# A change to a kernel

A Trainium2 kernel in raw Bass. Each change is traced through the code before it is run; then its result is given, and at the end why.

## The inputs

From the reference program:

~~~python
D_MODEL = 1024
BATCH = 1
SEQ = 512
DEPTH = 2
MEM_LEN = 256
D_POOL = D_MODEL // 2
POOL_WINDOWS = (2, 4, 8, 16)
N_POOL_GROUPS = len(POOL_WINDOWS)
POOL_GROUP_DIM = D_POOL // N_POOL_GROUPS
D_SG = D_MODEL // 2
N_SG_HEADS = 4
SG_HEAD_DIM = D_SG // N_SG_HEADS
CHUNK = 128
D_CONV = D_MODEL
CONV_WIDTH = 3
N_XHEADS = 4
XHEAD_DIM = D_MODEL // N_XHEADS
N_GROUPS = 4
EXPERTS_PER_GROUP = 8
N_EXPERTS = N_GROUPS * EXPERTS_PER_GROUP
TOP_K_INNER = 2
D_EXPERT = 512
DISPATCH_BLOCK = 128
N_EVEN = (DEPTH + 1) // 2
N_ODD = DEPTH // 2
ALPHA = (2.0 * DEPTH) ** 0.25
BETA = (8.0 * DEPTH) ** -0.25
LN_EPS = 1e-5
kernel_name = "hybrid_pool_sgate_shortconv_hmoe_deepnorm"
_drawn_inputs = setup_inputs
def setup_inputs(seed: int = 0) -> dict:
    key = jax.random.key(seed)
    ks = iter(jax.random.split(key, 40))
    f32 = jnp.float32
    D = D_MODEL
    def nrm(shape, scale):
        return jax.random.normal(next(ks), shape, f32) * scale
    d_in_even = D_POOL + 2 * D_SG
    return {
        "x": nrm((BATCH, SEQ, D), 1.0),
        "mem": nrm((BATCH, MEM_LEN, D), 1.0),
        "w_in_even": nrm((N_EVEN, D, d_in_even), D ** -0.5),
        "w_pool": nrm((N_EVEN, N_POOL_GROUPS, POOL_GROUP_DIM, POOL_GROUP_DIM), POOL_GROUP_DIM ** -0.5),
        "pool_scale": 1.0 + nrm((N_EVEN, D_POOL), 0.1),
        "ln_v_g": 1.0 + nrm((N_EVEN, D_SG), 0.02),
        "ln_v_b": nrm((N_EVEN, D_SG), 0.02),
        "w_spatial": nrm((N_EVEN, N_SG_HEADS, CHUNK, CHUNK), CHUNK ** -0.5),
        "b_spatial": 1.0 + nrm((N_EVEN, N_SG_HEADS, CHUNK), 0.1),
        "w_out_even": nrm((N_EVEN, D_POOL + D_SG, D), (D_POOL + D_SG) ** -0.5 * BETA),
        "w_in_odd": nrm((N_ODD, D, 3 * D_CONV), D ** -0.5),
        "conv_w": nrm((N_ODD, D_CONV, CONV_WIDTH), CONV_WIDTH ** -0.5),
        "conv_b": nrm((N_ODD, D_CONV), 0.02),
        "w_out_odd": nrm((N_ODD, D_CONV, D), D_CONV ** -0.5 * BETA),
        "wq_x": nrm((DEPTH, D, D), D ** -0.5),
        "wk_x": nrm((DEPTH, D, D), D ** -0.5),
        "wv_x": nrm((DEPTH, D, D), D ** -0.5 * BETA),
        "wo_x": nrm((DEPTH, D, D), D ** -0.5 * BETA),
        "ln_g": 1.0 + nrm((DEPTH, 3, D), 0.02),
        "ln_b": nrm((DEPTH, 3, D), 0.02),
        "wr_group": nrm((DEPTH, D, N_GROUPS), D ** -0.5),
        "br_group": nrm((DEPTH, N_GROUPS), 0.01),
        "wr_expert": nrm((DEPTH, N_GROUPS, D, EXPERTS_PER_GROUP), D ** -0.5),
        "br_expert": nrm((DEPTH, N_GROUPS, EXPERTS_PER_GROUP), 0.01),
        "w1": nrm((DEPTH, N_EXPERTS, D, D_EXPERT), D ** -0.5),
        "w3": nrm((DEPTH, N_EXPERTS, D, D_EXPERT), D ** -0.5),
        "w2": nrm((DEPTH, N_EXPERTS, D_EXPERT, D), D_EXPERT ** -0.5 * BETA),
    }
def setup_inputs(seed=0):
    import zlib
    import numpy as np
    out = dict(_drawn_inputs(seed))
    spreads = {}
    factors = {'ln_v_g': 24.374,
     'ln_v_b': 22.972,
     'conv_b': 5.206,
     'br_group': 47.615,
     'br_expert': 7.54,
     'b_spatial': 3.417}
    for name, (base, spread) in spreads.items():
        noise = np.random.default_rng([zlib.crc32(name.encode()), seed]).standard_normal(out[name].shape)
        drawn = base * np.exp(spread * noise) if base else spread * noise
        out[name] = __import__('jax').numpy.asarray(drawn.astype(out[name].dtype))
    for name, factor in factors.items():
        out[name] = (out[name] * factor).astype(out[name].dtype)
    return out
~~~

## The kernel

This version passes the check below. Parts that the changes do not touch are left out, as marked.

~~~python
from contextlib import ExitStack
import concourse.bass as bass
from concourse import mybir
F32, F32R, I32 = mybir.dt.float32, mybir.dt.float32r, mybir.dt.int32
ALU, ACT, AX = mybir.AluOpType, mybir.ActivationFunctionType, mybir.AxisListType
P = 128
D = 1024
KD = D // P
S = 512
TT = S // P
MEM = 256
MT = MEM // P
# ... lines 13 to 18 left out
EXPERTS = GROUPS * PER_GROUP
# ... lines 20 to 26 left out
PAIRS = EXPERTS // 2
# ... lines 28 to 32 left out
RING = 6
RAW = 2
SPLIT_HALVES = 2
BANKS = 8
PAIR_TILES = 6
XG0, XG1, HA, HB, TA, YA, TB, YB = range(8)
TILE_LAST = (HA, HA, HB, HB, YA, YB)
TILE_SLOT = (4, 5, 2, 3, 1, 0)
AHEAD = ((1, 0, 0, 0, 0, 0), (1, 1, 0, 0, 0, 0))
# ... lines 42 to 45 left out
def schedule():
    jobs, stream = {}, []
    count = [0]
    def job(*name):
        jobs[name] = count[0]
        count[0] += 1
        return jobs[name]
    def tile(kind, what, l, c, *last):
        stream.append((kind, (what, l, c), jobs.get(last)))
# ... lines 55 to 66 left out
        tile("whole" if l else "split", "k", l, c, "k", l, c, 1)
# ... lines 68 to 70 left out
        tile("whole" if l else "split", "v", l, c, "v", l, c, MT - 1)
# ... lines 72 to 75 left out
    def first_pair(l, js):
        for j in js:
            tile("moe", "moe", l, j)
    for l in range(DEPTH):
# ... lines 80 to 107 left out
        for c in range(2):
            for m in range(4):
                job("q", l, c, m)
            tile("split", "q", l, c, "q", l, c, 3)
        job("s", l, 0)
        job("s", l, 1)
        for j in range(8):
            if j + 2 < 8:
                job("s", l, j + 2)
            job("pt", l, j)
        for n in range(8):
            job("o", l, n)
        proj_rows(l, "wo")
        xt_jobs(3 * l + 2, [2])
        job("route", l, 2)
        if l == 0:
            k_tile(1, 0)
        xt_jobs(3 * l + 2, [3])
        job("route", l, 3)
        if l == 0:
            k_tile(1, 1)
            first_pair(l, (0, 1))
        job("rank", l)
        if l == 0:
            v_tile(1, 0)
            first_pair(l, (2, 3))
        job("table", l)
        if l == 0:
            v_tile(1, 1)
            tile("ahead", "ahead", l, 0, "route", l, TT - 1)
            first_pair(l, (4, 5))
        else:
            first_pair(l, [4])
            tile("ahead", "ahead", l, 1, "o", l, KD - 1)
            first_pair(l, (5, 0, 1, 2, 3))
            tile("ahead", "ahead", l, 0, "route", l, TT - 1)
        jobs["moe", l] = count[0]
        tile("pairs", "moe", l, None)
        count[0] += BANKS * PAIRS
        for t in range(TT):
            for c in range(2):
                job("sum", l, t, c)
        if l + 1 < DEPTH:
            xt_jobs(3 * l + 3, range(TT))
    return jobs, stream
def place_tiles(jobs, stream):
    uses, release = [0] * RING, [None] * RING
    tile_slots, splits, moe_uses = {}, {}, {}
    raws = 0
    for kind, name, last in stream:
        if kind in ("split", "whole"):
            slot = raws % RAW
            raws += 1
            free = release[slot]
            if kind == "split":
                number = len(splits)
                splits[name] = (number, last)
                release[slot] = ("split", number)
                for n in range(2):
                    release[RAW + 2 * (number % 2) + n] = ("filled", last)
            else:
                release[slot] = ("filled", last)
        elif kind == "moe":
            l, j = name[1:]
            slot = TILE_SLOT[j]
            moe_uses.setdefault(l, {})[slot] = uses[slot]
            free = release[slot]
        elif kind == "ahead":
            tile_slots[name] = (None, None, ("filled", last))
            continue
# ... lines 178 to 185 stand in the diff
    return tile_slots, splits, moe_uses
def count_highs():
    done, total = {}, 0
    for l in range(DEPTH):
        for step, n in ((("xt", 3 * l), 2 * TT), (("mix", l), TT if l else KD), (("mem", l), 0 if l else 1), (("xt", 3 * l + 1), 2 * TT), (("o", l), KD)):
            total += n
            done[step] = total
    return done
class Signals:
    def __init__(self, landed, filled, drained, gathered, silu, index_ready, stored, pool_step,
                 job0, slot_uses, ahead, runs, pair0, pairs):
        self.landed, self.filled, self.drained = landed, filled, drained
        self.gathered, self.silu, self.index_ready, self.stored = gathered, silu, index_ready, stored
        self.pool_step = pool_step
# ... lines 200 to 206 stand in the diff
        self.stored0 = self.rounds * runs
        self.step0 = (pairs + 2) * runs
    def bank(self, j):
        return (self.job0 + j) % BANKS
    def wait_filled(self, eng, j, p, before=0):
        eng.wait_ge(self.filled[self.bank(j)], (self.job0 + j) // BANKS + 1 - before + p)
    def wait_drained(self, eng, j, p, before=0):
        eng.wait_ge(self.drained[self.bank(j)], (self.job0 + j) // BANKS + 1 - before + p)
def trunk(nc, x, mem, w_in_even, w_pool, pool_scale, ln_v_g, ln_v_b, w_spatial, b_spatial,
          w_out_even, w_in_odd, conv_w, conv_b, w_out_odd, wq_x, wk_x, wv_x, wo_x,
          ln_g, ln_b, wr_group, br_group, wr_expert, br_expert, w1, w3, w2, out):
    jobs, stream = schedule()
    tile_slots, splits, moe_uses = place_tiles(jobs, stream)
    highs_done = count_highs()
    with ExitStack() as ctx:
        def sb(name, shape, dt=F32):
            return ctx.enter_context(nc.sbuf_tensor(name, shape, dt))
        def sem(name):
            return ctx.enter_context(nc.semaphore(name))
        def parts(name, at_, chunks, width):
            return nc.alloc_sbuf_tensor_at(name, [P, chunks, width], F32R, offset=at_)
        def next_at():
            return (nc.sbuf_base + 31) // 32 * 32
        ring_at = next_at()
        ring = sb("ring", [P, RING, KD * HALF])
        xs = sb("xs", [P, TT, D])
        area_x_at = next_at()
        area_x = sb("area_x", [P, 4096])
        area_a_at = next_at()
        area_a = sb("area_a", [P, 4096])
        area_b_at = next_at()
        area_b = sb("area_b", [P, 4160])
        slot_bytes = 4 * KD * HALF
        w_hi = [parts(f"w_hi{n}", ring_at + (RAW + 2 * n) * slot_bytes, KD, HALF) for n in range(2)]
        w_lo = [parts(f"w_lo{n}", ring_at + (RAW + 2 * n + 1) * slot_bytes, KD, HALF) for n in range(2)]
        mem_hi = parts("mem_hi", area_b_at, KD, MEM)
        mem_lo = parts("mem_lo", area_b_at + 4 * KD * MEM, KD, MEM)
        x_hi, x_lo = parts("x_hi", area_x_at, KD, S), parts("x_lo", area_a_at, KD, S)
        o_hi, o_lo = parts("o_hi", area_a_at, KD, S), parts("o_lo", area_b_at, KD, S)
        area_kv = sb("area_kv", [P, 4096])
        area_e = sb("area_e", [P, 2560])
        work = sb("work", [P, 2, D])
        gb = sb("gb", [P, 2, D])
        ident = sb("ident", [P, P])
        ones = sb("ones", [P, P])
        before = sb("before", [P, P])
        wr = sb("wr", [P, KD, NROUTE])
        br = sb("br", [P, NROUTE])
        stats = sb("stats", [P, 12])
        mean_var = [sb(f"mean_var{n}", [P, 2]) for n in range(2)]
        var_eps = [sb(f"var_eps{n}", [P, 1]) for n in range(2)]
        rstd = [sb(f"rstd{n}", [P, 1]) for n in range(2)]
        minus_half = sb("minus_half", [P, 1])
        pscale = sb("pscale", [P, 4])
        inv_count = sb("inv_count", [P, PAD])
        convw = sb("convw", [P, KD, 3])
        convb = sb("convb", [P, KD])
        smax = sb("smax", [P, 2, 2])
        nsmax = sb("nsmax", [P, 2, 2])
        ssum = sb("ssum", [P, 2, 2])
        srec = sb("srec", [P, 2, 2])
        iota_e = sb("iota_e", [P, EXPERTS])
        first_more = sb("first_more", [P, EXPERTS])
        iota_s = sb("iota_s", [P, SLOTS])
        number_a = sb("number_a", [P, 2 * TT])
        place = sb("place", [P, 2 * TT], I32)
        place_lo = sb("place_lo", [P, 2 * TT], I32)
        gates = sb("gates", [P, TT, 2])
        raw = sb("raw", [P, BLOCKS], I32)
        to_row = sb("to_row", [P, BLOCKS], I32)
# ... lines 277 to 281 left out
        ps = ctx.enter_context(nc.psum_tensor("ps", [P, BANKS, HALF], F32))
        tile_ahead = [area[:, :].rearrange("p (k n) -> p k n", k=KD) for area in (area_x, area_kv)]
# ... lines 284 to 319 left out
        slot = small(TT * EXPERTS).rearrange("p (t e) -> p t e", t=TT)
# ... lines 321 to 342 left out
        landed = [sem(f"slot_landed{n}") for n in range(RING)]
        filled = [sem(f"bank_filled{n}") for n in range(BANKS)]
        drained = [sem(f"bank_drained{n}") for n in range(BANKS)]
# ... lines 346 to 351 left out
        ahead_landed = [sem(f"ahead_landed{j}") for j in range(2)]
# ... lines 353 to 370 left out
        mixt_ready = sem("mixt_ready")
        chosen_ready = sem("chosen_ready")
        place_ready = sem("place_ready")
        gate_in_ready = sem("gate_in_ready")
        gate_exp_ready = sem("gate_exp_ready")
        rows_known = sem("rows_known")
        more_known = sem("more_known")
        xg_cleared = sem("xg_cleared")
        x_stored = sem("x_stored")
        y_landed = [sem(f"y_landed{t}") for t in range(TT)]
        diag_set = sem("diag_set")
        row_centred = sem("row_centred")
        out_stored = sem("out_stored")
        pool_step = sem("pool_step")
        index_seen = sem("index_seen")
        gathered = [sem(f"gathered{u}") for u in range(2)]
        silu_done = sem("silu_done")
        index_ready = [[sem(f"index_ready{u}{b}") for b in "ab"] for u in range(2)]
        stored = [[sem(f"stored{u}{b}") for b in "ab"] for u in range(2)]
        main, rest = [], []
        for l in range(DEPTH):
            main.append(Signals(landed, filled, drained, gathered, silu_done, index_ready, stored, pool_step,
                                jobs["moe", l], moe_uses[l], AHEAD[l], l, 0, PAIRS))
            m = f"more{l}"
            rest.append(Signals([sem(f"{m}_landed{n}") for n in range(RING)],
                                [sem(f"{m}_filled{n}") for n in range(BANKS)],
                                [sem(f"{m}_drained{n}") for n in range(BANKS)],
                                [sem(f"{m}_gathered{u}") for u in range(2)], sem(f"{m}_silu"),
                                [[sem(f"{m}_index{u}{b}") for b in "ab"] for u in range(2)],
                                [[sem(f"{m}_stored{u}{b}") for b in "ab"] for u in range(2)],
                                sem(f"{m}_step"), BANKS, [0] * RING, (0,) * PAIR_TILES, 0, PAIRS, MORE_PAIRS))
        def wait_filled(eng, *name):
            eng.wait_ge(filled[jobs[name] % BANKS], jobs[name] // BANKS + 1)
        def wait_drained(eng, *name):
            eng.wait_ge(drained[jobs[name] % BANKS], jobs[name] // BANKS + 1)
        def bank(*name):
            return ps[:, jobs[name] % BANKS, :]
        def is_drained(*name):
            return drained[jobs[name] % BANKS], 1
        def tile_view(slot, k):
            return ring[:, slot, 0:k * (KD * HALF // k)].rearrange("p (k n) -> p k n", k=k)
        split_chunks = KD // SPLIT_HALVES
        def split_number(what, l, c):
            return splits[what, l, c][0]
        def wait_pair_free(eng, number):
            if number >= 2:
                last = next(j for n, j in splits.values() if n == number - 2)
                eng.wait_ge(filled[last % BANKS], last // BANKS + 1)
        block = ctx.enter_context(nc.Block())
        @block.sync
        def _(sp):
            def halves(w, cols):
                return w.rearrange("(k p) n -> p k n", p=P)[:, :, cols]
            def cut(c):
                return slice(c * HALF, (c + 1) * HALF)
            source = {}
            for c, what in enumerate(("pool_a", "gate_u", "gate_v")):
                source[what, 0, 0] = halves(w_in_even[0], cut(c))
            for c in range(2):
                source["mix", 0, c] = halves(w_out_even[0], cut(c))
                source["mix", 1, c] = halves(w_out_odd[0], cut(c))
                for n, what in enumerate(("bg", "cg", "z")):
                    source[what, 1, c] = halves(w_in_odd[0], cut(2 * n + c))
                for l in range(DEPTH):
                    for what, w in (("q", wq_x), ("k", wk_x), ("v", wv_x), ("wo", wo_x)):
                        source[what, l, c] = halves(w[l], cut(c))
            def wait_free(free):
                if free and free[0] == "filled":
                    sp.wait_ge(filled[free[1] % BANKS], free[1] // BANKS + 1)
                elif free:
# ... lines 441 to 455 stand in the diff
                        sp.wait_ge(sig.stored[u][b], 16 * (sig.stored0 + sig.rounds))
            def load_outputs(l):
                wait_stored(main[l])
                for t in range(TT):
                    sp.dma_start(y_pair[t], y_dram[l].rearrange("(t p r) n -> t p (r n)", p=P, r=4)[t]).then_inc(y_landed[t], 16)
            def load_x(t):
                sp.dma_start(xs[:, t, :], x[0, t * P:(t + 1) * P, :]).then_inc(x_landed[t], 16)
            for n, (kind, name, _) in enumerate(stream):
                l = name[1]
                if n == 0:
                    load_x(0)
                    for half, signal in enumerate((half_landed, landed[tile_slots[name][0]])):
                        ks = slice(half * split_chunks, (half + 1) * split_chunks)
                        sp.dma_start(tile_view(tile_slots[name][0], KD)[:, ks, :], source[name][:, ks, :]).then_inc(signal, 16)
                    for t in range(1, TT):
                        load_x(t)
                    continue
                if n == 2:
                    sp.dma_start(mem_rows[:, :, :], mem[0].rearrange("(m p) d -> p m d", p=P)).then_inc(mem_landed, 16)
                if kind in ("split", "whole"):
                    slot, _, free = tile_slots[name]
                    wait_free(free)
                    sp.dma_start(tile_view(slot, KD), source[name]).then_inc(landed[slot], 16)
                    if name == ("cg", 1, 0):
                        load_outputs(0)
                elif kind == "moe":
                    wait_free(tile_slots[name][2])
# ... lines 483 to 494 stand in the diff
                        with sp.Fori(0, MORE_PAIRS) as i:
                            a = sp.value_load(more[0:1, bass.ds(2 * i + 1, 1)], min_val=0, max_val=EXPERTS - 1)
                            b = sp.value_load(more[0:1, bass.ds(2 * i + 2, 1)], min_val=0, max_val=EXPERTS - 1)
                            load_pair(l, rest[l], i, (a, b))
                        for j in set(TILE_LAST):
                            rest[l].wait_filled(sp, j, MORE_PAIRS - 1)
                        wait_stored(rest[l])
                    if l + 1 == DEPTH:
                        load_outputs(l)
            for t in range(TT):
                sp.wait_ge(x_ready, TT * (3 * DEPTH - 1) + t + 1)
                sp.dma_start(out[0, t * P:(t + 1) * P, :], xs[:, t, :]).then_inc(out_stored, 16)
            sp.wait_ge(out_stored, 16 * TT)
        @block.tensor
        def _(pe):
            order = [0]
            def begin(*name):
                n = jobs[name]
                assert n == order[0], name
                order[0] += 1
                if n >= BANKS:
                    pe.wait_ge(drained[n % BANKS], n // BANKS)
                return ps[:, n % BANKS, :], filled[n % BANKS]
            def weights(what, l, c):
                slot, uses, _ = tile_slots[what, l, c]
                pe.wait_ge(landed[slot], 16 * uses)
                return tile_view(slot, KD)
            known = set()
            def split_product(dst, tile, x_known, operands, w_low_last=False):
                number = split_number(*tile)
                passes = ((0, 0), (1, 0), (0, 1)) if w_low_last else ((0, 0), (0, 1), (1, 0))
                for n, (x_low, w_low) in enumerate(passes):
                    if n == 0 or x_low:
                        x_known(x_low)
                    for k in range(KD):
                        if k % split_chunks == 0 and not x_low and (number, w_low, k) not in known:
                            known.add((number, w_low, k))
                            pe.wait_ge(w_lo_set if w_low else w_hi_set, SPLIT_HALVES * number + k // split_chunks + 1)
                        stationary, moving = operands(k, x_low, w_low)
                        mm = pe.matmul(dst, stationary, moving, start=(n == 0 and k == 0),
                                       stop=(n == 2 and k == KD - 1))
                return mm
            def columns(name, tile, m, x_known):
                turn = split_number(*tile) % 2
                dst, done = begin(*name)
                split_product(dst, tile, x_known, lambda k, x_low, w_low: (
                    (w_hi, w_lo)[w_low][turn][:, k, m * P:(m + 1) * P], (x_hi, x_lo)[x_low][:, k, :])).then_inc(done, 1)
            def rows(name, tile, parts_, t, x_known, w_low_last=False):
                turn = split_number(*tile) % 2
                dst, done = begin(*name)
                split_product(dst, tile, x_known, lambda k, x_low, w_low: (
                    parts_[x_low][:, k, t * P:(t + 1) * P], (w_hi, w_lo)[w_low][turn][:, k, :]), w_low_last)\
                    .then_inc(done, 1)
            def mem_known(low):
                if ("mem", low) not in known:
                    known.add(("mem", low))
                    pe.wait_ge(mem_lo_set if low else hi_set, 1 if low else highs_done["mem", 0])
            def xt_known(site, ts=range(TT)):
                def wait(low):
                    if ("xt", site, low, ts[-1]) in known:
                        return
                    known.add(("xt", site, low, ts[-1]))
                    if not low:
                        pe.wait_ge(hi_set, highs_done["xt", site] - 2 * (TT - 1 - ts[-1]))
                    else:
                        for t in ts:
                            for g in range(2):
                                wait_drained(pe, "xt", site, t, g)
                return wait
# ... lines 564 to 664 left out
                t, hp = j // 2, j % 2
                dst, done = begin("s", l, j)
                for h in range(2):
                    for k in range(2):
                        n = 2 * (2 * hp + h) + k
                        mm = pe.matmul(dst[:, h * MEM:(h + 1) * MEM], qt[:, n, t * P:(t + 1) * P], kt[:, n, :],
                                       start=(k == 0), stop=(k == 1))
                mm.then_inc(done, 1)
            def attention(l):
                for c in range(2):
                    for m in range(4):
                        columns(("q", l, c, m), ("q", l, c), m, xt_known(3 * l + 1))
                for c in range(2):
                    for j in range(2):
                        wait_drained(pe, "k", l, c, j)
                    for m in range(4):
                        wait_drained(pe, "q", l, c, m)
                scores(l, 0)
                scores(l, 1)
                for j in range(8):
                    if j + 2 < 8:
                        scores(l, j + 2)
                    pe.wait_ge(p_ready, 8 * l + j + 1)
                    transposes(("pt", l, j), [work[:, j % 2, q * P:(q + 1) * P] for q in range(4)])
                for c in range(2):
                    for m in range(MT):
                        wait_drained(pe, "v", l, c, m)
                for j in range(8):
                    wait_drained(pe, "pt", l, j)
                for n in range(8):
                    dst, done = begin("o", l, n)
                    for m in range(MT):
                        mm = pe.matmul(dst, va[:, m, n * P:(n + 1) * P], pt[:, n // 2, m, :],
                                       start=(m == 0), stop=(m == MT - 1))
                    mm.then_inc(done, 1)
                def mixed(low, t, c):
                    if (t, c) != ROWS_ORDER[0]:
                        return
                    if not low:
                        pe.wait_ge(hi_set, highs_done["o", l])
                    else:
                        for n in range(8):
                            wait_drained(pe, "o", l, n)
                rows_both(l, "wo", (o_hi, o_lo), mixed)
            def route(l, t):
                wait_xt(3 * l + 2, [t])
                pe.wait_ge(router_landed, 16 * 5 * (l + 1))
                dst, done = begin("route", l, t)
                for k in range(KD):
                    mm = pe.matmul(dst[:, 0:NROUTE], xt[:, k, t * P:(t + 1) * P], wr[:, k, :],
                                   start=(k == 0), stop=(k == KD - 1))
                mm.then_inc(done, 1)
            def rank(l):
                pe.wait_ge(chosen_ready, l + 1)
                dst, done = begin("rank", l)
                width = (TT + 1) * EXPERTS
                pe.matmul(dst[:, 0:width], before[:, :], chosen, start=True, stop=False)
                for b in range(1, TT + 1):
                    mm = pe.matmul(dst[:, b * EXPERTS:width], ones[:, :], chosen[:, 0:width - b * EXPERTS],
                                   start=False, stop=(b == TT))
                mm.then_inc(done, 1)
            def slot_table(l):
                pe.wait_ge(place_ready, l + 1)
                dst, done = begin("table", l)
                for n in range(2 * TT):
                    mm = pe.matmul(dst[:, 0:BLOCKS], at_slot[:, n, :], at_block[:, n, :],
                                   start=(n == 0), stop=(n == 2 * TT - 1))
                mm.then_inc(done, 1)
            def pair(sig, u, i):
# ... lines 734 to 744 stand in the diff
                    return ps[:, sig.bank(j), :]
                pe.wait_ge(sig.gathered[u], 16 * (sig.gathered0 + 1 + i))
                for j in (XG0, XG1):
                    dst = bank_of(j)
                    for q in range(4):
                        k = 4 * (j - XG0) + q
                        mm = pe.transpose(dst[:, q * P:(q + 1) * P], xg[u][:, k:D:KD], ident[:, :])
                    mm.then_inc(sig.filled[sig.bank(j)], 1)
                sig.wait_drained(pe, XG0, p)
                sig.wait_drained(pe, XG1, p)
                for b, j in enumerate((HA, HB)):
                    ws = [tile(2 * b, 8), tile(2 * b + 1, 8)]
                    dst = bank_of(j)
                    for k in range(KD):
                        for half in range(2):
                            mm = pe.matmul(dst[half * SLOTS:(half + 1) * SLOTS, :],
                                           xgt[:, k, b * SLOTS:(b + 1) * SLOTS], ws[half][:, k, :],
                                           start=(k == 0), stop=(k == KD - 1))
                    mm.then_inc(sig.filled[sig.bank(j)], 1)
                for b, (jh, jt, jy) in enumerate(((HA, TA, YA), (HB, TB, YB))):
                    pe.wait_ge(ident_set, 2)
                    sig.wait_drained(pe, jh, p)
                    dst = bank_of(jt)
                    for q in range(4):
                        mm = pe.transpose(dst[:, q * SLOTS:(q + 1) * SLOTS], hid[b][:, q * P:(q + 1) * P],
                                          ident[0:SLOTS, 0:SLOTS])
                    mm.then_inc(sig.filled[sig.bank(jt)], 1)
                    w = tile(4 + b, 4)
                    sig.wait_drained(pe, jt, p)
                    dst = bank_of(jy)
                    for q in range(4):
                        for half in range(2):
                            mm = pe.matmul(dst[half * SLOTS:(half + 1) * SLOTS, :], hidt[b][:, q, :],
# ... lines 778 to 786 stand in the diff
                pe.wait_ge(more_known, l + 1)
                count = pe.value_load(more[0:1, 0:1], min_val=0, max_val=MORE_BLOCKS - 1)
                with pe.If(count > 0):
                    for j in range(BANKS):
                        main[l].wait_drained(pe, j, PAIRS - 1)
                    for n in range(BANKS):
                        pe.sem_inc(rest[l].filled[n], 1)
                        pe.sem_inc(rest[l].drained[n], 1)
                    with pe.Fori(0, rest[l].rounds) as i:
                        for u in range(2):
                            pair(rest[l], u, i)
                    for j in range(BANKS):
                        rest[l].wait_drained(pe, j, MORE_PAIRS - 1)
            def sums(l):
                pe.wait_ge(diag_set, l + 1)
                for t in range(TT):
                    for c in range(2):
                        dst, _ = begin("sum", l, t, c)
                        pe.matmul(dst, diag[:, 2 * TT, :], xs[:, t, c * HALF:(c + 1) * HALF], start=True, stop=False)
                for t in range(TT):
                    pe.wait_ge(y_landed[t], 16 * (l + 1))
                    for c in range(2):
                        n = jobs["sum", l, t, c] % BANKS
                        for e in range(2):
                            mm = pe.matmul(ps[:, n, :], diag[:, 2 * t + e, :],
                                           y_pair[t][:, e * D + c * HALF:e * D + (c + 1) * HALF], start=False, stop=(e == 1))
                        mm.then_inc(filled[n], 1)
            pe.wait_ge(ident_set, 2)
            for l in range(DEPTH):
                if l == 0:
                    even_mixer()
                else:
                    odd_mixer()
                if l == 0:
                    for c in range(2):
                        split_keys(c)
                    for c in range(2):
                        split_values(c)
                transpose_x(3 * l + 1, range(TT))
                attention(l)
                transpose_x(3 * l + 2, [2])
                route(l, 2)
                if l == 0:
                    keys(1, 0)
                transpose_x(3 * l + 2, [3])
                route(l, 3)
                if l == 0:
                    keys(1, 1)
                rank(l)
                if l == 0:
                    values(1, 0)
                slot_table(l)
                if l == 0:
                    values(1, 1)
                experts(l)
                sums(l)
                if l + 1 < DEPTH:
                    transpose_x(3 * l + 3, range(TT))
        @block.scalar
        def _(act):
            def drain(name, dst, src, func=ACT.Copy, **how):
                wait_filled(act, *name)
                act.activation(dst, src, func, **how).then_inc(*is_drained(*name))
            def high(dst, src, func=ACT.Copy, **how):
                act.activation(dst, src, func, **how).then_inc(hi_set, 1)
            def high_xt(site, ts=range(TT)):
                for t in ts:
                    for g in range(2):
                        wait_filled(act, "xt", site, t, g)
                        high(x_hi[:, 4 * g:4 * g + 4, t * P:(t + 1) * P],
# ... lines 857 to 863 left out
            def split_weights(what, l, c):
                number = split_number(what, l, c)
                slot, uses, _ = tile_slots[what, l, c]
                wait_pair_free(act, number)
                for n in range(SPLIT_HALVES):
                    if number == 0 and n == 0:
                        act.wait_ge(half_landed, 16)
                    else:
                        act.wait_ge(landed[slot], 16 * uses)
                    ks = slice(n * split_chunks, (n + 1) * split_chunks)
                    act.activation(w_hi[number % 2][:, ks, :], tile_view(slot, KD)[:, ks, :], ACT.Copy).then_inc(w_hi_set, 1)
# ... lines 875 to 957 left out
            def pair(sig, u, i):
                p = 2 * i + u
                for j in (XG0, XG1):
                    sig.wait_filled(act, j, p)
                    g = 4 * (j - XG0)
                    act.activation(xgt[:, g:g + 4, :], ps[:, sig.bank(j), :].rearrange("p (q s) -> p q s", q=4),
                                   ACT.Copy).then_inc(sig.drained[sig.bank(j)], 1)
                for b, j in enumerate((HA, HB)):
                    sig.wait_filled(act, j, p)
                    act.activation(silu_sb[b], ps[0:SLOTS, sig.bank(j), :], ACT.Silu).then_inc(sig.silu, 1)
                for b, j in enumerate((TA, TB)):
                    sig.wait_filled(act, j, p)
                    act.activation(hidt[b], ps[:, sig.bank(j), 0:4 * SLOTS].rearrange("p (q s) -> p q s", q=4),
                                   ACT.Copy).then_inc(sig.drained[sig.bank(j)], 1)
            def experts(l):
                with act.Fori(0, main[l].rounds) as i:
                    for u in range(2):
                        pair(main[l], u, i)
                act.wait_ge(more_known, l + 1)
                count = act.value_load(more[0:1, 0:1], min_val=0, max_val=MORE_BLOCKS - 1)
                with act.If(count > 0):
                    with act.Fori(0, rest[l].rounds) as i:
                        for u in range(2):
                            pair(rest[l], u, i)
# ... lines 982 to 1014 left out
        def _(dve):
# ... lines 1016 to 1045 left out
            def split_weights(what, l, c):
                number = split_number(what, l, c)
                slot, uses, _ = tile_slots[what, l, c]
                wait_pair_free(dve, number)
                for n in range(SPLIT_HALVES):
                    ks = slice(n * split_chunks, (n + 1) * split_chunks)
                    dve.wait_ge(w_hi_set, SPLIT_HALVES * number + n + 1)
                    dve.tensor_tensor(w_lo[number % 2][:, ks, :], tile_view(slot, KD)[:, ks, :],
                                      w_hi[number % 2][:, ks, :].bitcast(F32), ALU.subtract).then_inc(w_lo_set, 1)
            def layer_norm(site, residual, ahead=False, between=lambda t: None):
# ... lines 1056 to 1059 left out
                def end(t, begun):
# ... lines 1061 to 1070 left out
                    for signal, value in read[t][len(pieces):]:
                        dve.wait_ge(signal, value)
# ... lines 1073 to 1076 left out
                for t in range(1, TT):
                    if ahead:
# ... lines 1079 to 1101 left out
            def from_experts(l):
                def residual(t):
# ... lines 1104 to 1106 left out
                    for c in range(2):
                        n = jobs["sum", l, t, c]
                        read.append((drained[n % BANKS], n // BANKS + 1))
# ... lines 1110 to 1225 left out
            def router(l):
# ... lines 1227 to 1267 left out
                link(dve.scalar_tensor_tensor(out=slot, in0=rank_hi, scalar=0.0, in1=base_n.unsqueeze(1).broadcast_to(rows),
                                              op0=ALU.is_gt, op1=ALU.mult))
                link(dve.tensor_tensor(slot, slot, rank_hi, ALU.add))
                link(dve.tensor_tensor(slot, slot, iota_e[:, :].unsqueeze(1).broadcast_to(rows), ALU.add))
                link(dve.scalar_tensor_tensor(out=slot, in0=rank_i, scalar=float(SLOTS), in1=slot, op0=ALU.mult, op1=ALU.add))
                for c in range(2):
                    link(dve.tensor_tensor(cand, oh[c], slot, ALU.mult))
# ... lines 1275 to 1312 left out
            def pair(sig, u, i):
                p = 2 * i + u
                for b, j in enumerate((HA, HB)):
                    dve.wait_ge(sig.silu, sig.silu0 + 2 * p + b + 1)
                    dve.tensor_tensor(hid[b].rearrange("s (q p) -> s p q", q=4),
                                      silu_sb[b].rearrange("s (p q) -> s p q", q=4),
                                      ps[SLOTS:P, sig.bank(j), :].rearrange("s (p q) -> s p q", q=4), ALU.mult)\
                       .then_inc(sig.drained[sig.bank(j)], 1)
                for b, j in enumerate((YA, YB)):
                    dve.wait_ge(sig.index_ready[u][b], sig.index0[u] + i + 1)
                    sig.wait_filled(dve, j, p)
                    dve.tensor_copy(ysb[u][b], ps[:, sig.bank(j), :]).then_inc(sig.drained[sig.bank(j)], 1)
            def experts(l):
                with dve.Fori(0, main[l].rounds) as i:
                    for u in range(2):
                        pair(main[l], u, i)
                dve.wait_ge(more_known, l + 1)
                count = dve.value_load(more[0:1, 0:1], min_val=0, max_val=MORE_BLOCKS - 1)
                with dve.If(count > 0):
                    with dve.Fori(0, rest[l].rounds) as i:
                        for u in range(2):
                            pair(rest[l], u, i)
# ... lines 1335 to 1339 left out
            for l in range(DEPTH):
# ... lines 1341 to 1360 left out
                if l + 1 < DEPTH:
                    split_weights("cg", 1, 0)
                    layer_norm(3 * l + 2, from_experts(l), ahead=True)
                    for t in range(TT):
                        low_xt(3 * l + 3, t)
                else:
                    layer_norm(3 * l + 2, from_experts(l), ahead=True)
        @block.gpsimd
        def _(pool):
# ... lines 1370 to 1418 left out
            def step(l, sig, u, i):
# ... lines 1420 to 1423 left out
                for b in range(2):
                    if u or sig.stored0 or not isinstance(i, int):
# ... lines 1426 to 1434 left out
            def pairs(l, sig):
# ... lines 1436 to 1441 left out
                with pool.Fori(1, sig.rounds) as i:
                    for u in range(2):
                        step(l, sig, u, i)
                for u in range(2):
                    pool.wait_ge(sig.gathered[u], 16 * (sig.gathered0 + 1 + sig.rounds))
                    for b in range(2):
                        pool.wait_ge(sig.stored[u][b], 16 * (sig.stored0 + sig.rounds))
                        pool.wait_ge(sig.index_ready[u][b], sig.index0[u] + sig.rounds + 1 - u)
            def experts(l):
                pairs(l, main[l])
# ... lines 1452 to 1458 left out
            pool.affine_select(out=before[:, :], in_=ones[:, :], compare_op=ALU.is_gt, fill=0.0, base=0,
# ... lines 1460 to 1500 left out
_INS = ["x", "mem", "w_in_even", "w_pool", "pool_scale", "ln_v_g", "ln_v_b", "w_spatial", "b_spatial",
        "w_out_even", "w_in_odd", "conv_w", "conv_b", "w_out_odd", "wq_x", "wk_x", "wv_x", "wo_x",
        "ln_g", "ln_b", "wr_group", "br_group", "wr_expert", "br_expert", "w1", "w3", "w2"]
# ... lines 1504 to 1518 left out
~~~

## The check

Each version is built for the chip and then run in the instruction-level simulator with its race detector on. The run must end, and the outputs must be finite and agree with the reference within bounds. A version can fail by a data race, a semaphore race, a deadlock, NaN or inf, wrong values, a read of memory that it has not written, or a refusal by the build. The simulator fills memory that was never written with NaN and refuses most reads of bytes that still belong to an earlier tile.

## Change 1, to the kernel above

~~~diff
--- before.py
+++ after.py
@@ -178,8 +178,8 @@
         else:
             l = name[1]
             for j, slot in enumerate(TILE_SLOT):
-                uses[slot] += PAIRS - 1 - AHEAD[l][j]
-                release[slot] = ("filled", jobs["moe", l] + BANKS * (PAIRS - 1) + TILE_LAST[j])
+                uses[slot] += PAIRS // (1 + AHEAD[l][j]) - 1
+                release[slot] = ("filled", jobs["moe", l] + BANKS * (PAIRS - 1 - AHEAD[l][j]) + TILE_LAST[j])
             continue
         uses[slot] += 1
         tile_slots[name] = (slot, uses[slot], free)
@@ -200,7 +200,7 @@
         self.ahead = ahead
         self.job0, self.slot_uses, self.pair0, self.pairs = job0, slot_uses, pair0, pairs
         self.rounds = pairs // 2
-        self.runs = runs
+        self.ahead0 = (self.rounds * runs, 0)
         self.gathered0 = (self.rounds + 1) * runs
         self.silu0 = 2 * pairs * runs
         self.index0 = ((self.rounds + 1) * runs, self.rounds * runs)
@@ -441,15 +441,16 @@
                     sp.wait_ge(w_lo_set, SPLIT_HALVES * (free[1] + 1))
             def expert_rows(w, l, e, k):
                 return w[l, bass.ds(e, 1)].rearrange("o (p k) n -> p (o k) n", k=k)
-            def load_expert(l, sig, j, blocks):
+            def load_expert(l, sig, j, blocks, apart=False):
                 a, b = blocks
                 w, e, k = ((w1, a, 8), (w3, a, 8), (w1, b, 8), (w3, b, 8), (w2, a, 4), (w2, b, 4))[j]
                 slot = TILE_SLOT[j]
-                sp.dma_start(tile_view(slot, k), expert_rows(w, l, e, k)).then_inc(sig.landed[slot], 16)
-            def load_pair(l, sig, i, blocks, js=range(PAIR_TILES)):
+                place_, signal = (tile_ahead[j], ahead_landed[j]) if apart else (tile_view(slot, k), sig.landed[slot])
+                sp.dma_start(place_, expert_rows(w, l, e, k)).then_inc(signal, 16)
+            def load_pair(l, sig, p, blocks, js=range(PAIR_TILES), apart=False):
                 for j in js:
-                    sig.wait_filled(sp, TILE_LAST[j], i, before=1)
-                    load_expert(l, sig, j, blocks)
+                    sig.wait_filled(sp, TILE_LAST[j], p, before=1)
+                    load_expert(l, sig, j, blocks, apart)
             def wait_stored(sig):
                 for u in range(2):
                     for b in range(2):
@@ -483,12 +484,16 @@
                     load_expert(l, main[l], name[2], (0, 1))
                 elif kind == "ahead":
                     wait_free(tile_slots[name][2])
-                    j = name[2]
-                    sp.dma_start(tile_ahead[j], expert_rows((w1, w3)[j], l, 2, 8)).then_inc(ahead_landed[j], 16)
+                    load_expert(l, main[l], name[2], (2, 3), apart=True)
                 else:
-                    load_pair(l, main[l], 1, (2, 3), [j for j in range(PAIR_TILES) if not AHEAD[l][j]])
-                    with sp.Fori(2, PAIRS) as i:
-                        load_pair(l, main[l], i, (2 * i, 2 * i + 1))
+                    early = [j for j in range(PAIR_TILES) if AHEAD[l][j]]
+                    others = [j for j in range(PAIR_TILES) if not AHEAD[l][j]]
+                    with sp.Fori(1, PAIRS // 2) as i:
+                        for u in range(2):
+                            p = 2 * i + (u - 1)
+                            load_pair(l, main[l], p, (4 * i + 2 * u, 4 * i + (2 * u + 1)), early, apart=(u == 1))
+                            load_pair(l, main[l], p, (4 * i + (2 * u - 2), 4 * i + (2 * u - 1)), others)
+                    load_pair(l, main[l], PAIRS - 1, (2 * PAIRS - 2, 2 * PAIRS - 1), others)
                     sp.wait_ge(more_known, l + 1)
                     count = sp.value_load(more[0:1, 0:1], min_val=0, max_val=MORE_BLOCKS - 1)
                     with sp.If(count > 0):
@@ -734,11 +739,10 @@
                 p = 2 * i + u
                 def tile(j, k):
                     slot = TILE_SLOT[j]
-                    if sig.ahead[j] and isinstance(i, int) and u == 1:
-                        pe.wait_ge(ahead_landed[j], 16 if j else 16 * (sig.runs + 1))
+                    if sig.ahead[j] and u == 1:
+                        pe.wait_ge(ahead_landed[j], 16 * (sig.ahead0[j] + 1 + i))
                         return tile_ahead[j]
-                    apart = 0 if isinstance(i, int) else sig.ahead[j]
-                    pe.wait_ge(sig.landed[slot], 16 * (sig.slot_uses[slot] + 1 - apart + p))
+                    pe.wait_ge(sig.landed[slot], 16 * (sig.slot_uses[slot] + 1 + (i if sig.ahead[j] else p)))
                     return tile_view(slot, k)
                 def bank_of(j):
                     sig.wait_drained(pe, j, p, before=1)
@@ -778,9 +782,7 @@
                                            w[:, q, half * HALF:(half + 1) * HALF], start=(q == 0), stop=(q == 3))
                     mm.then_inc(sig.filled[sig.bank(jy)], 1)
             def experts(l):
-                for u in range(2):
-                    pair(main[l], u, 0)
-                with pe.Fori(1, main[l].rounds) as i:
+                with pe.Fori(0, main[l].rounds) as i:
                     for u in range(2):
                         pair(main[l], u, i)
                 order[0] += BANKS * PAIRS
~~~

### Trace

1. Hunks in order.
 - `place_tiles`: changes the use count and the release job of ring slots 4 and 5 (tiles 0 and 1) where `AHEAD` is 1.
 - `Signals`: drops `self.runs` and adds `ahead0 = (rounds * runs, 0)`.
 - `load_expert` and `load_pair`: gain `apart`, which picks `tile_ahead[j]` (area_x or area_kv) and `ahead_landed[j]`.
 - "ahead" branch: loads through `load_expert` with blocks (2, 3).
 - "pairs" branch: one loop over i = 1..7, two halves each, then a tail for pair 15.
 - `tile` on the tensor queue: new wait counts. Every odd pair now reads `tile_ahead`, not only pair 1.
 - `experts` on the tensor queue: the loop starts at 0 and the peeled pairs go.

2. Constants. EXPERTS = 32 follows from the 4 by 8 expert shape, so PAIRS = 16 and `main[l].rounds` = 8. `AHEAD[0]` marks tile 0 only; `AHEAD[1]` marks tiles 0 and 1. `TILE_SLOT` puts tile 0 in slot 4 and tile 1 in slot 5.

3. Which pair does each load carry? `early`, u=0: blocks (4i, 4i+1), which is pair 2i, into the ring. `early`, u=1: (4i+2, 4i+3), pair 2i+1, into `tile_ahead`. `others`, u=0: (4i-2, 4i-1), pair 2i-1. `others`, u=1: (4i, 4i+1), pair 2i.
 - i=1: early 2 and 3, others 1 and 2.
 - i=4: early 8 and 9, others 7 and 8.
 - i=7: early 14 and 15, others 13 and 14.
 - The tail gives others pair 15, blocks (30, 31).
 Pair 0 comes from the "moe" tiles and early pair 1 from the "ahead" tile. Every pair from 0 to 15 gets every tile once, and the largest block is 31, inside the 32 experts.

4. Is a buffer overwritten while still read? `wait_filled(..., p, before=1)` asks for `(job0 + j) // BANKS + p`, so pair p-1 has finished `TILE_LAST[j]`.
 - Early u=0 has p = 2i-1 and waits for HA of pair 2i-2, the last reader of slot 4 or 5 before pair 2i.
 - Early u=1 has p = 2i and waits for HA of pair 2i-1, the last reader of `tile_ahead`.
 - Others at 2i-1 and 2i wait for 2i-2 and 2i-1, their own predecessors.
 - The tail has p = 15 and waits for pair 14.
 Tiles 0 and 1 are both read in the HA matmuls. `mm.then_inc(sig.filled[sig.bank(j)], 1)` sits on the last of those, and the Trainium skill's TensorE page says matmuls start and complete in program order. The waits cover all readers.

5. Do the tensor waits match the landings? Layer 0, slot 4: one "moe" load plus seven early u=0 loads makes eight. Pair 2i waits for `16 * (slot_uses + 1 + i)`: i=0 needs the first, i=4 the fifth, i=7 the eighth. `place_tiles` adds 16 // 2 - 1 = 7 to the first use, also eight. Unmarked tiles have 1 + 15 = 16 loads, and `uses` adds 15. They wait with p, from 1 to 16. Layer 1 starts from the updated `moe_uses`, so the bases agree.

6. `ahead_landed[0]`: layer 0 has one "ahead" load plus seven, eight in all. Its waits run 16*(0+1+i), i = 0..7, up to 128. Layer 1 has `ahead0[0]` = 8 * 1 = 8, so its waits run from 144 to 256. `ahead_landed[1]` is used in layer 1 only, base 0, from 16 to 128. The zero in the tuple is therefore right, since layer 0 never raises that semaphore.

7. Can increments of two DMAs in flight meet one wait? The DMA page warns of that where two share a semaphore. The load for pair 3 is issued only after HA of pair 1, which itself waited for the full count of the pair 1 load. The same chain holds on slot 4 between pairs 2i-2 and 2i. Only one load per such semaphore is outstanding.

8. Does the sync queue block itself? At i=1, u=0 waits need pair 0 through HA, HB, YA and YB, all loaded before. Then u=1 first waits for HA of pair 1: early pair 1 came from "ahead", and others pair 1 was issued just above. At i=4, u=1 needs pair 7: its early part was issued at i=3, u=1, and its others at i=4, u=0. The tail needs pair 14, whose early part is from i=7, u=0 and others from i=7, u=1. Pair 15 then has all. No load is queued behind a wait that needs it.

9. Does anything else claim area_x or area_kv during the longer hold? `x_hi` lies in area_x; its next writer in the print is `high_xt` for site 3, which waits for "xt" fills that the tensor queue issues after `sums(0)`, itself after `experts(0)`. `keys(1, ...)` and `values(1, ...)` fill layer 1 operands in layer 0, and layer 0 does not mark tile 1, so area_kv is untouched there. In layer 1 the first load into it waits for job ("o", 1, 7), after the attention's reads. `load_outputs` begins with `wait_stored`, behind the last Y products, so even a `y_pair` inside these areas would follow HA of pair 15. The placement of `diag`, `y_pair` and the small expert buffers is left out. Buffers used afresh by every pair already coexisted with the pair 1 load.

10. Release of slot 4 is now pair 14, job `BANKS * 14 + HA`. Could a later split overwrite slots 2 to 5 early? Splits after layer 0 first need a raw tile in slot 0 or 1, and those are released by YB or YA of pair 15. `split_weights` waits for that landing on the scalar queue, and the vector queue follows `w_hi_set`. Those slots are finished by then.

11. Unpeeled tensor loop. `pair` with i=0 asks for drained `(job0 + j) // BANKS + 0`, the same as the old static value; gathered is `gathered0 + 1 + i`. Nothing in the printed pair needs a static i any more. The scalar and vector queues already loop from 0.

12. The overflow path: `rest` has `ahead` all zero, so its tiles use `slot_uses + 1 + p` with p counted from 0. `load_pair(l, rest[l], i, (a, b))` passes the pair number as p and leaves `apart` False. It is unaffected.

13. Names and operands. `tile_ahead[j]` is [P, 8, 512], as is `expert_rows` with k=8; F32 in both, a plain copy. The printed users of `sig.runs` are gone; whether a left-out line reads it cannot be told. Expressions such as `2 * i + (u - 1)` add a negative constant to a loop register; their lowest values are 1 and block 2, so none goes negative.

14. Weighing. Counts, pair numbers, guards and queue order all agree on the first, middle and last trips. The riskiest new access is the repeated DMA into `tile_ahead[0]` over area_x up to pair 15. `sig.wait_filled(sp, TILE_LAST[j], p, before=1)` closes it against the matmuls, and `wait_stored` with the job order closes it against later users. What remains open is the left-out placement and any unseen use of `runs`. The forecast is a pass.

Verdict before the run: it passes the check (chance of passing: 86 in 100).

### Result

The version passed the check.

## Why change 1 passed

A near version failed with a data race:

~~~text
RaceCondition: Single-core race (core 0)
WRITE(ring) without proper synchronization with prior op WRITE(ring) that updates slot_landed4 to 272, but this WRITE only waited on slot_landed4 >= 256. Both are SDMA packets (numbered per (queue, engine) ring, over the whole run, in the order their producers registered them): prior is packets on HWDGE queue of SP (qSPDynamicHW) engines 0,1,2,3,4,5,6,7,8,9,10,11,12,13,14,15 (#143 on engine 0); current is packets on HWDGE queue of SP (qSPDynamicHW) engines 0,1,2,3,4,5,6,7,8,9,10,11,12,13,14,15 (#149 on engine 0): same ring (engine 0), but no packet from #143 up to (not including) #149 carries  [cut]
[cut]
~~~

From that version to this one (the hunks that bear on the fault; 3 others are left out):

~~~diff
--- before.py
+++ after.py
@@ -442,13 +442,14 @@
             def expert_rows(w, l, e, k):
                 return w[l, bass.ds(e, 1)].rearrange("o (p k) n -> p (o k) n", k=k)
-            def load_expert(l, sig, j, blocks):
+            def load_expert(l, sig, j, blocks, apart=False):
                 a, b = blocks
                 w, e, k = ((w1, a, 8), (w3, a, 8), (w1, b, 8), (w3, b, 8), (w2, a, 4), (w2, b, 4))[j]
                 slot = TILE_SLOT[j]
-                sp.dma_start(tile_view(slot, k), expert_rows(w, l, e, k)).then_inc(sig.landed[slot], 16)
-            def load_pair(l, sig, i, blocks, js=range(PAIR_TILES)):
+                place_, signal = (tile_ahead[j], ahead_landed[j]) if apart else (tile_view(slot, k), sig.landed[slot])
+                sp.dma_start(place_, expert_rows(w, l, e, k)).then_inc(signal, 16)
+            def load_pair(l, sig, p, blocks, js=range(PAIR_TILES), apart=False):
                 for j in js:
-                    sig.wait_filled(sp, TILE_LAST[j], i, before=1)
-                    load_expert(l, sig, j, blocks)
+                    sig.wait_filled(sp, TILE_LAST[j], p, before=1)
+                    load_expert(l, sig, j, blocks, apart)
             def wait_stored(sig):
                 for u in range(2):
@@ -484,12 +485,13 @@
                 elif kind == "ahead":
                     wait_free(tile_slots[name][2])
-                    j = name[2]
-                    sp.dma_start(tile_ahead[j], expert_rows((w1, w3)[j], l, 2, 8)).then_inc(ahead_landed[j], 16)
+                    load_expert(l, main[l], name[2], (2, 3), apart=True)
                 else:
                     early = [j for j in range(PAIR_TILES) if AHEAD[l][j]]
                     others = [j for j in range(PAIR_TILES) if not AHEAD[l][j]]
-                    with sp.Fori(1, PAIRS - 1) as i:
-                        load_pair(l, main[l], i, (2 * i + 2, 2 * i + 3), early)
-                        load_pair(l, main[l], i, (2 * i, 2 * i + 1), others)
+                    with sp.Fori(1, PAIRS // 2) as i:
+                        for u in range(2):
+                            p = 2 * i + (u - 1)
+                            load_pair(l, main[l], p, (4 * i + 2 * u, 4 * i + (2 * u + 1)), early, apart=(u == 1))
+                            load_pair(l, main[l], p, (4 * i + (2 * u - 2), 4 * i + (2 * u - 1)), others)
                     load_pair(l, main[l], PAIRS - 1, (2 * PAIRS - 2, 2 * PAIRS - 1), others)
                     sp.wait_ge(more_known, l + 1)
@@ -738,9 +740,8 @@
                 def tile(j, k):
                     slot = TILE_SLOT[j]
-                    if sig.ahead[j] and isinstance(i, int) and u == 1:
-                        pe.wait_ge(ahead_landed[j], 16 if j else 16 * (sig.runs + 1))
+                    if sig.ahead[j] and u == 1:
+                        pe.wait_ge(ahead_landed[j], 16 * (sig.ahead0[j] + 1 + i))
                         return tile_ahead[j]
-                    apart = 0 if isinstance(i, int) else sig.ahead[j]
-                    pe.wait_ge(sig.landed[slot], 16 * (sig.slot_uses[slot] + 1 - apart + p))
+                    pe.wait_ge(sig.landed[slot], 16 * (sig.slot_uses[slot] + 1 + (i if sig.ahead[j] else p)))
                     return tile_view(slot, k)
                 def bank_of(j):
~~~

The easiest place to break is a reload of `tile_view(slot, k)` for slot 4. `sig.wait_filled(sp, TILE_LAST[j], p, before=1)` proves only that pair p-1 has finished HA, so the buffer's previous tile must belong to pair p-1 or earlier.

Here `p = 2 * i + (u - 1)` with `apart=(u == 1)` guarantees that. At u=0, pair 2i enters the ring after HA of pair 2i-2, the slot's previous user. At u=1, pair 2i+1 enters `tile_ahead` after HA of pair 2i-1. On the tensor queue, `if sig.ahead[j] and u == 1:` reads the same split.

The near version put every early pair i+1 into the ring, behind a wait for pair i-1. From i=2 the slot still held pair i. In layer 0, slot 4 took 15 loads, up to 240. Layer 1's first load made 256, pair 2's made 272, and pair 3's write knew only 256: the message's numbers. #143 and #149 are six loads apart, one trip. HA of pair 1 could not vouch for pair 2's landing, since both its tiles were in `tile_ahead`. By the code, the overwrite of an unread pair 2 is also possible; the message shows only the two writes.

The rule comes from the code and the message; the DMA page agrees that ring order does not order completed writes.

On a chip. No chip run of this version is shown, and a pass in the simulator leaves that open.

The trace in hindsight. The forecast was right. Step 4 decided it, with step 3's pair numbers and step 7's chain on slot 4: each load waits for the pair that last used its own buffer. Recounted: eight loads on layer 0's slot 4, `ahead_landed[0]` waits from 16 to 128 and then 144 to 256, tail pair 15 behind pair 14. Steps 9 and 13 rested on left-out placement and on an unseen use of `runs`; the pass settles that the build needs no `sig.runs` and that no race over those areas was reported in this run.

To carry over. When loads are issued a pair earlier or alternate between two buffers, find for each load which pair last used that same buffer, and check that the wait names that pair's last read, not merely an earlier pair's.
